# A change to a kernel

A Trainium2 kernel in Tile. Each change is traced through the code before it is run; then its result is given, and at the end why.

## The inputs

From the reference program:

~~~python
D_MODEL = 1024
BATCH = 1
SEQ = 512
DEPTH = 1
GRID_W = 64
CTX_LEN = 256
D_A = D_MODEL
HEAD_A = 64
H_A = D_A // HEAD_A
R_W = 64
R_A = 64
R_G = 128
SHIFT_W = 3
GN_EPS = 64e-5
D_B = D_MODEL
CHUNK = 128
G_B = 8
C_B = D_B // G_B
N_EXP = 16
CAP_FACTOR = 2
D_FF = 2 * D_MODEL
N_RWKV = 3 * D_A + 2 * R_W + 2 * R_A + R_G
N_IN = N_RWKV + 2 * D_B + 2 * D_MODEL
ALPHA = (2 * DEPTH) ** 0.25
BETA = (8 * DEPTH) ** -0.25
LN_EPS = 1e-5
_first_inputs = first_inputs
_narrow_inputs = first_inputs
DEPTH_2 = 2
N_EVEN = (DEPTH_2 + 1) // 2
N_ODD = DEPTH_2 // 2
EPS = 1e-6
DA_HEADS = 4
DA_HEAD_DIM = 64
DA_WIDTH = DA_HEADS * 2 * DA_HEAD_DIM
Q_BLOCK = 128
T5_BUCKETS = 32
T5_MAX_DIST = 128
LRU_WIDTH = D_MODEL // 2
LRU_BLOCKS = 8
LRU_BLOCK = LRU_WIDTH // LRU_BLOCKS
CONV_W = 4
CONV_PAD = (2, 1)
LRU_C = 8.0
EVEN_IN = 4 * DA_WIDTH + 2 * LRU_WIDTH
EVEN_MIX = DA_WIDTH + LRU_WIDTH
NA_HEADS = 16
NA_HEAD_DIM = 64
NA_WIDTH = NA_HEADS * NA_HEAD_DIM
NA_WIN_R = 8
NA_WIN_C = 16
def setup_inputs(seed=0):
    out = dict(first_inputs(seed))
    for name, value in second_inputs(seed + 1).items():
        if name != "x":
            out[name + "_2"] = value
    return out
def setup_inputs(seed=0):
    import zlib
    import numpy as np
    out = dict(_drawn_inputs(seed))
    spreads = {}
    factors = {'ada_b_2': 6.959,
     'norm_g_2': 8.0,
     'final_g_2': 8.519,
     't5_table_2': 8.0,
     'da_lam_2': 8.0,
     'da_subln_g_2': 8.0,
     'lru_conv_b_2': 8.0,
     'lru_w_a_2': 3.358,
     'lru_b_a_2': 47.69,
     'lru_b_x_2': 8.0,
     'na_rpb_2': 8.0}
    for name, (base, spread) in spreads.items():
        noise = np.random.default_rng([zlib.crc32(name.encode()), seed]).standard_normal(out[name].shape)
        drawn = base * np.exp(spread * noise) if base else spread * noise
        out[name] = __import__('jax').numpy.asarray(drawn.astype(out[name].dtype))
    for name, factor in factors.items():
        out[name] = (out[name] * factor).astype(out[name].dtype)
    return out
~~~

## The kernel

This version passes the check below. Parts that the changes do not touch are left out, as marked.

~~~python
import math
from collections import deque
from contextlib import ExitStack
import numpy as np
import concourse.bacc as _bacc
import concourse.bass as bass
import concourse.tile as _tile
from concourse import mybir
from concourse.bass_utils import run_bass_kernel_spmd as _run
F32 = mybir.dt.float32
F32R = mybir.dt.float32r
F16 = mybir.dt.float16
# ... lines 13 to 21 left out
ALPHA = 2.0 ** 0.25
# ... lines 23 to 27 left out
def _consts():
    f = np.float32
    out = {}
    ident = np.eye(128, dtype=f)
# ... lines 32 to 96 left out
    for n, nm in enumerate(("lru_w_a_2", "lru_w_x_2")):
# ... lines 98 to 119 left out
    kk = np.arange(256)
# ... lines 121 to 128 left out
    A = dict(_consts())
# ... lines 130 to 168 left out
def ap_of(view, free):
    return bass.AP(view.tensor, view.offset, [list(view.ap[0])] + [list(f) for f in free])
class K:
    def __init__(self, tc, A, dbg=None):
        self.tc = tc
        self.nc = tc.nc
        self.A = A
# ... lines 176 to 180 left out
    def pool(self, ctx, name, bufs=1, space=None, side=None):
        if side is not None:
            return ctx.enter_context(self.tc.tile_pool(name=name, bufs=bufs, side=side))
        if space is None:
            return ctx.enter_context(self.tc.tile_pool(name=name, bufs=bufs))
        return ctx.enter_context(self.tc.tile_pool(name=name, bufs=bufs, space=space))
    def mm(self, out, lhsT, rhs, start=True, stop=True):
        self.queue(self.nc.tensor.matmul(out, lhsT, rhs, start=start, stop=stop))
        n = math.prod(rhs.shape[1:])
        self.work += max(n * (4 if rhs.dtype == F32 else 1) * lhsT.shape[0] / 128, 48) + 24
    def tp(self, out, in_):
        self.queue(self.nc.tensor.transpose(out, in_, self.cb["ident"]))
        self.work += 280
    def queue(self, ins):
        if self.in_order:
            if self.last is not None:
# ... lines 197 to 217 left out
                nc.vector.scalar_tensor_tensor(t, t, -0.5, x, ALU.mult, ALU.mult)
            nc.vector.scalar_tensor_tensor(out if it == 2 else y, t, 1.5, y, ALU.add, ALU.mult)
    def ln_stats(self, pool, xs, n, eps, tag):
        nc = self.nc
        mv = pool.tile([128, n, 2], F32, name=tag + "mv", tag=tag + "mv")
# ... lines 223 to 229 stand in the diff
        rs = pool.tile([128, n], F32, name=tag + "rs", tag=tag + "rs")
        self.rsqrt(pool, rs, ve, n, tag)
        return mv, rs
    def setup(self, ctx):
        nc, A = self.nc, self.A
        self.per = per = self.pool(ctx, "per")
        cb = per.tile([128, 391], F32, name="cb")
        nc.sync.dma_start(cb, A["c_base"])
        self.cb = {k: cb[:, a:b] for k, (a, b) in CB.items()}
        self.sc = per.tile([128, 8, 32], F32, name="sc")
        with self.tc.tile_pool(name="cvp", bufs=1) as cp:
# ... lines 241 to 243 left out
            nc.scalar.activation(th, cv, AF.Tanh, scale=0.5)
# ... lines 245 to 250 left out
    def rowcast(self, pst, tag, dst, src, idx):
        nc = self.nc
        for h in range(2):
            p = pst.tile([128, 4, 128], F32, "rowc", tag)
            for c in range(4):
                self.mm(p[:, c, :], src[idx(4 * h + c)].to_broadcast([128, 128]), self.cb["ident"])
            nc.scalar.copy(dst[:, 512 * h:512 * h + 512], p.rearrange("p a b -> p (a b)"))
    def layer_norm(self, pool, X, g, b, tag):
        nc = self.nc
        mv, rs = self.ln_stats(pool, [X[:, i, :] for i in range(4)], 4, 1e-5, tag)
        for i in range(4):
            v = X[:, i, :]
            nc.vector.tensor_scalar(v, v, mv[:, i, 0:1], rs[:, i:i + 1], ALU.subtract, ALU.mult)
# ... lines 264 to 289 stand in the diff
    def mods(self, pool, ps, src, blocks, dst, boff, ptag):
        nc = self.nc
        for b in blocks:
            w = pool.tile([128, 8, 512], F32, name="adaw", tag="adaw")
            nc.sync.dma_start(w, src[:, 512 * b:512 * (b + 1)].rearrange("(k p) f -> p k f", p=128))
# ... lines 295 to 301 left out
            for i in range(4):
                self.mm(q[:, i, :], s[:, 128 * i:128 * (i + 1)], self.cb["msel"])
            bb = self.adab[:, boff + 4 * b:boff + 4 * b + 4].unsqueeze(2).to_broadcast([128, 4, 4])
            nc.vector.tensor_tensor(dst[:, 4 * b:4 * b + 4, :], q, bb, ALU.add)
    def mods1(self, pool, ps, src, b, S, ptag):
        nc = self.nc
        p = ps.tile([128, 128], F32, "adap1", ptag)
        cols = src[:, 128 * b:128 * (b + 1)].rearrange("(k p) f -> p k f", p=128)
        for h in range(2):
            w = pool.tile([128, 4, 128], F32, name="adaw1", tag="wst")
# ... lines 312 to 314 left out
        nc.scalar.copy(S, p)
    def mods4(self, ps, S, dst, off, ptag):
        q = ps.tile([128, 4, 4], F32, "adaq4", ptag)
        for i in range(4):
            self.mm(q[:, i, :], S[:, i, :], self.cb["msel"])
        self.nc.vector.tensor_tensor(dst, q, self.adab[:, off:off + 4].unsqueeze(2).to_broadcast([128, 4, 4]), ALU.add)
def body(tc, A, out, dbg=None, upto="all"):
    with ExitStack() as ctx:
# ... lines 323 to 325 left out
        if got is None or upto in ("sgu", "rwkv"):
            return
        xp = k.pool(ctx, "x1p")
        X1 = xp.tile([128, 4, 1024], F32, name="X1")
        H = [xp.tile([128, 8, 512], F32R, name=f"hh{i}") for i in range(2)]
        pst = ps2(k.pool(ctx, "ps2", 1, PSUM), dict(c=4, b=2, g=2))
        st = t2(k, ctx, pst, X1, H, *got, upto)
        if st is not None:
            t3(k, pst, X1, H, out, st, upto)
# ... lines 335 to 338 left out
        p, kk, c = i
        return self.tiles[kk // 4][p, kk % 4, c]
def drain(gen):
    while True:
        try:
            next(gen)
        except StopIteration as e:
            return e.value
def t1(k, ctx, upto):
    nc, A, tc = k.nc, k.A, k.tc
    with ExitStack() as c1:
# ... lines 350 to 353 left out
        pst = ps2(k.pool(c1, "ps1", 1, PSUM))
        HX = [hp.tile([128, 8, 512], F32R, name=f"hx{i}") for i in range(2)]
        wp = k.pool(c1, "wp", 3)
        sp = k.pool(c1, "small", 1)
# ... lines 358 to 366 left out
        def wload(src, n=128, pool=None):
            pool = pool or wp
            H, L = [], []
            for a in (0, 4):
                wl = pool.tile([128, 4, n], F32R, name="wl", tag="wl")
                wh = pool.tile([128, 4, n], F32R, name="wh", tag="wh")
                w = pool.tile([128, 4, n], F32, name="wst", tag="wst")
                nc.sync.dma_start(w, src[:, a:a + 4])
                nc.scalar.copy(wh, w)
                nc.gpsimd.tensor_tensor(wl, w, wh.bitcast(F32), ALU.subtract)
                H.append(wh)
                L.append(wl)
            return Cut(H), Cut(L)
        def gemm3(p, L, R, ls, rs):
            seq = ((0, 0), (0, 1), (1, 0))
            for kk in range(8):
                for n, (a, b) in enumerate(seq):
                    k.mm(p, L[a][ls(kk)], R[b][rs(kk)], kk == 0 and n == 0, kk == 7 and n == 2)
        sl = lambda kk: (slice(None), kk, slice(None))
        def zsteps(ci, c=True, W=None):
            W = W or wload(A["wz"][ci])
# ... lines 388 to 418 left out
        px, pc = zchunk(0)
# ... lines 420 to 423 left out
        px, pc = zchunk(1)
# ... lines 425 to 428 left out
        nc.scalar.activation(SG, SG, AF.Tanh, scale=0.5)
# ... lines 430 to 435 left out
        with k.tc.tile_pool(name="cst", bufs=2) as cst:
            for j in range(8):
                for q in range(2):
                    W = wload(A["wz"][3 + 3 * j + q])
# ... lines 440 to 450 left out
def t1_h(k, pst, HX, HC):
    nc, A = k.nc, k.A
    with ExitStack() as c2:
        ap = k.pool(c2, "adap", 2)
        xp = k.pool(c2, "xp", 1)
        sp = k.pool(c2, "sp", 2)
# ... lines 457 to 463 left out
        for (src, n, H, ci) in ((ct, 2, HC, 1), (xt, 4, HX, 0)):
            mv, rs = k.ln_stats(sp, [src[:, i, :] for i in range(n)], n, 1e-5, f"l{n}")
# ... lines 466 to 479 left out
def t1_sgu(k, pst, zchunk, wload, HX, YS):
    nc, A = k.nc, k.A
    with ExitStack() as c2:
        up = k.pool(c2, "up")
        wvp = k.pool(c2, "wvp", 3)
        sp = k.pool(c2, "usp", 2)
        U = up.tile([128, 8, 512], F32, name="U")
        V = up.tile([128, 4, 1024], F32, name="V")
        rows = up.tile([128, 2, 1024], F32, name="srows")
# ... lines 489 to 493 left out
        for q in range(4):
            W = wload(A["wzv"][q], 256, wvp)
# ... lines 496 to 502 left out
        mv, rs = k.ln_stats(sp, [V[:, i, :] for i in range(4)], 4, 1e-5, "ls")
# ... lines 504 to 519 left out
def t1_rwkv(k, ctx, ch, pst, wp, zsteps, wload, shift, L, YS, YA, GD, PC, upto):
    nc, A = k.nc, k.A
    cb = k.cb
    CH = ExitStack()
    with CH as c2:
# ... lines 525 to 530 left out
        with k.tc.tile_pool(name="mlt", bufs=1) as mp:
# ... lines 532 to 541 left out
        sp = k.pool(c2, "rs", 2)
# ... lines 543 to 558 left out
        SL = [slice(0, 4), slice(4, 8)]
# ... lines 560 to 567 left out
        def weights(j, t):
            js = slice(128 * j, 128 * j + 128)
            for nm, shp, src in (("wa2", [128, 2, 128], A["wa2"][:, :, js]), ("g2", [128, 128], A["g2"][:, js])):
                t[nm] = tp.tile(shp, F32, name=nm, tag=nm, bufs=2)
# ... lines 572 to 579 left out
        def load_k2(j, t):
            pss = pst.tile([128, 6, 2], F32, "ss", "g")
            for i in range(6):
                k.mm(pss[:, i, :], t["sq"][:, 128 * i:128 * i + 128], cb["hsel"])
            ss = sp.tile([128, 12], F32, name="ss", tag="ss")
            nc.vector.tensor_scalar(ss, pss.rearrange("p a b -> p (a b)"), 1e-12, None, ALU.max)
            t["rs"] = rs = sp.tile([128, 12], F32, name="rskk", tag="rskk")
            k.rsqrt(sp, rs, ss, 12, "rk")
            yield 0
        def load_k3(j, t):
            kt, rs = t["k"], t["rs"]
            t["kk"] = kk = tp.tile([128, 768], F32, name="kk", tag="kk", bufs=2)
# ... lines 592 to 622 left out
        def prep(j, t, part, free):
# ... lines 624 to 645 left out
            for s in range(2):
                nc.scalar.activation(sig[:, s, :], pw[s][:, 0, :], AF.Tanh, scale=0.5,
                                     bias=L["a0h"][:, 2 + dirs[s], j:j + 1])
            th = gp.tile([128, 2, 256], F32, name="th", tag="th")
            for s in range(2):
                nc.scalar.activation(th[:, s, :], pw[s][:, 1, :], AF.Tanh, scale=0.5,
                                     bias=L["a0h"][:, dirs[s], j:j + 1])
# ... lines 653 to 660 left out
            E = EP[env["ng"] % 3]
# ... lines 662 to 670 left out
            for h, (a, b) in enumerate(HALF):
# ... lines 672 to 674 left out
                nc.vector.scalar_tensor_tensor(bq, sv(th[a:b]), 1.0, winh(t["kk"], (a, b)), ALU.add, ALU.mult)
                eng.tensor_tensor(kq, sv(kd[a:b]), winh(t["k"], (a, b)), ALU.mult)
                if x:
                    sf = dirs.index(0)
                    ws = slice(256 * sf, 256 * sf + 256)
# ... lines 680 to 684 left out
            def late():
                W = g["W"] = gp.tile([128, 8, 2, 128], F32, name="W", tag="W", bufs=3)
# ... lines 687 to 694 left out
                    eng.tensor_tensor(wv[:, :, :, 0:64], winh(t["kk"], (a, b)), eview(0, 2), ALU.mult)
# ... lines 696 to 698 left out
                LS = g["LS"] = gp.tile([128, 2, 8, 64], F32, name="LS", tag="LS", bufs=3)
# ... lines 700 to 707 left out
                AM = g["AM"] = gp.tile([128, 8, 128], F32, name="AM", tag="AM", bufs=3)
# ... lines 709 to 739 left out
                    t["Y"] = gp.tile([128, 8, 64], F32, name="Y", tag="Y", bufs=2)
# ... lines 741 to 748 left out
        def invert(g, s):
# ... lines 750 to 752 left out
            TT = g["TT"]
# ... lines 754 to 762 left out
            for lv in range(1, 6):
# ... lines 764 to 766 left out
                P = gp.tile([128, 4, 64], F16, name="P", tag=f"P{s}")
# ... lines 768 to 770 left out
                X = gp.tile([128, 2, 4, 64], F16, name="XX", tag=f"XX{s}", bufs=2)
# ... lines 772 to 798 left out
        def chain(j, t, g, part):
            R = t["RX"] if part else t["RC"]
            E, W, AM, LS, TT = g["E"], g["W"], g["AM"], g["LS"], g["TT"]
            for i in range(4):
# ... lines 803 to 820 left out
                if not last:
                    SD = sp.tile([128, 2, 64], F32, name="SD", tag="SD", bufs=1)
                    for s in range(2):
                        col = 1 if dirs[s] else 64
                        for h, (a, b) in enumerate(HALF):
                            nc.scalar.activation(SD[a:b, s, :], R[a:b, us[s], h, :], AF.Copy,
                                                 scale=E[a:b, us[s], col:col + 1])
# ... lines 828 to 848 left out
                    p = pst.tile([128, 2, 64], F32, "ss", "c")
# ... lines 850 to 876 left out
        def finish1(j, t):
            Y = t["Y"]
# ... lines 879 to 887 left out
            rs = sp.tile([128, 8], F32, name="grs", tag="grs")
# ... lines 889 to 891 left out
        def finish2(j, t):
            Y = t["Y"]
# ... lines 894 to 922 left out
                f = wp.tile([128, 4, 128], F32, name="wst", tag="wst").rearrange("p a b -> p (a b)")
# ... lines 924 to 927 left out
        def branch(wn, R, n, cs, g, acc):
            for c in cs:
                W = wload(A[wn][c])
# ... lines 931 to 933 left out
                    f = wp.tile([128, 4, 128], F32, name="wst", tag="wst").rearrange("p a b -> p (a b)")
# ... lines 935 to 946 left out
        def rows(ctx_, nm, n):
            return [ctx_.enter_context(k.tc.tile_pool(name=nm + str(i), bufs=1, side="right"))
                    .tile([128, n, 512], F32R, name=f"{nm}r{i}") for i in range(2)]
        def branch_b(j, t):
            ch.close()
            with ExitStack() as cs:
                R = rows(cs, "wb", 8)
# ... lines 954 to 967 left out
        def mod1(b):
            while pend:
                k.mods4(pst, *pend.pop(), "g")
            if b % 4 == 0:
                env["S"] = tp.tile([128, 4, 128], F32, name="adas4", tag="adas4")
            c = b - 32
            src, n = (A["ada1"], 16 + b) if b < 32 else (A["ada2"][c // 24], c % 24)
# ... lines 975 to 1105 left out
def t2(k, ctx, pst, X1, MG, R7, PC, upto):
    nc, A, tc = k.nc, k.A, k.tc
    cb = k.cb
    R7, c7 = R7
    with ExitStack() as c1:
# ... lines 1111 to 1116 left out
            w = ring[-1].tile([128, 4096], F32, name="ew", tag="ew")
# ... lines 1118 to 1123 left out
        XN = [m.rearrange("p c (i t) -> p i c t", i=4) for m in MG]
        r = {}
        with ExitStack() as c2:
            merge(k, c2, pst, rp, X1, MG, XN, R7, PC, r)
# ... lines 1128 to 1132 left out
        mp = c1.enter_context(tc.tile_pool(name="moe", bufs=1, side="right"))
        sp = c1.enter_context(tc.tile_pool(name="msp2", bufs=2, side="right"))
        XE, SL = {}, {}
        gt = mp.tile([128, 1024], F32, name="gt2")
        GC = mp.tile([128, 16], F32, name="GC")
        aff = mp.tile([128, 4, 16], F32, name="affk")
# ... lines 1139 to 1141 left out
        def slots(q):
            SL[q] = mp.tile([128, 4, 256], F32R, name="SL", tag="SL", bufs=2)
# ... lines 1144 to 1148 left out
        def gather(q):
            XE[q] = mp.tile([128, 8, 256], F32, name="XE", tag="XE", bufs=2)
            for c in range(8):
# ... lines 1152 to 1155 left out
                nc.scalar.activation(XE[q][:, c, :], p, AF.Identity, scale=sc2[:, c:c + 1],
                                     bias=k.mod[:, 24 + c, 0:1])
        def scatter_rows(g):
            S = []
            SF = SL[g // 2].bitcast(F32)
            o = 128 * (g % 2)
            for n in range(2):
                p = pst.tile([128, 512], F32, "sa", "b")
                for i in range(4):
                    ts = slice(128 * i, 128 * i + 128)
                    if n == 0:
                        nc.tensor.transpose(p[:, ts], SF[:, i, o:o + 128], cb["ident"])
                        continue
                    for h in range(2):
                        k.mm(p[64 - 64 * h:128 - 64 * h, ts],
                             SF[:, i, o + 64 * h:o + 64 * h + 64], cb["ident"])
                S.append(sp.tile([128, 512], F32R, name="S", tag=f"S{n}", bufs=1))
                (nc.scalar.copy, nc.vector.tensor_copy)[n](S[n], p)
# ... lines 1174 to 1178 left out
                        k.mm(pg[64 * h:64 * h + 64, n, 0:1], SF[:, i, o + 64 * n:o + 64 * n + 64], aff[:, i, e:e + 1],
                             i == 0, i == 3)
            nc.vector.tensor_copy(GC[:, 2 * g:2 * g + 2], pg[:, :, 0])
            return S
        slots(0)
# ... lines 1184 to 1199 stand in the diff
            for q in range(2):
                ph = []
                for wn in ("e1", "e3"):
                    p = pst.tile([128, 512], F32, "ph", "c")
                    for b in range(2):
                        fs = slice(1024 * q + 512 * b, 1024 * q + 512 * b + 512)
                        w = wtile(A[wn][e][:, fs], 8)
                        for kk in range(8):
                            k.mm(p[64 * b:64 * b + 64, :], XE[e // 4][:, kk, es], w[:, kk, :], kk == 0, kk == 7)
                    ph.append(p)
                hid = sp.tile([128, 512], F32, name="hid", tag="hid", bufs=1)
                nc.scalar.activation(hid, ph[0], AF.Silu)
                nc.vector.tensor_tensor(hid, hid, ph[1], ALU.mult)
                pt = pst.tile([128, 4, 128], F32, "pt", "b")
                for c in range(4):
                    nc.tensor.transpose(pt[:, c, :], hid[:, 128 * c:128 * c + 128], cb["ident"])
# ... lines 1216 to 1220 left out
                if q == 0 and e % 2 == 0:
                    S = scatter_rows(e // 2)
            if e == 11:
                cr.close()
                t3_consts(k, sp.tile([128, 512], F32, name="t3c", tag="hid", bufs=1))
            if e == 12:
                rows = mp.tile([128, 8, 256], F32, name="l2rows", tag="XE", bufs=2)
                rows = rows.rearrange("p (a b) n -> p a (b n)", a=2)
                nc.sync.dma_start(rows, A["rows"][4:6].unsqueeze(0).to_broadcast([128, 2, 1024]))
            py = pst.tile([128, 512], F32, "py", "b")
# ... lines 1231 to 1238 left out
            if lo == 0:
                Y = [[sp.tile([128, 512], F32R, name=f"Y{a}{b}", tag=f"Y{a}{b}", bufs=1) for b in range(2)]
                     for a in range(2)]
            yf = sp.tile([128, 512], F32, name="yf", tag="yf", bufs=1)
            for h in range(2):
                o = 64 * (h ^ lo)
                r_ = slice(o, o + 64)
                nc.vector.scalar_tensor_tensor(yf[r_, :], py[r_, :], GC[r_, e:e + 1], gt[r_, 512 * h:512 * h + 512],
                                               ALU.mult, ALU.mult)
                nc.scalar.copy(Y[0][h][r_, :], yf[r_, :])
# ... lines 1249 to 1284 stand in the diff
    cb = k.cb
    rw = rp.tile([128, 8, 16], F32, name="rw")
    cr = rp.tile([128, 320], F32, name="cr")
    nc.sync.dma_start(rw, A["rw"])
    nc.sync.dma_start(cr, A["c_route"])
# ... lines 1290 to 1293 left out
    wp = c2.enter_context(tc.tile_pool(name="wop", bufs=2, side="right"))
    W7 = [wp.tile([128, 8, 128], F32R, name=f"w7{i}", bufs=1) for i in range(2)]
    WO = [[wp.tile([128, 8, 512], F32R, name=f"wo{h}{i}", bufs=1) for i in range(2)] for h in range(2)]
    def wsplit(n, dst, src):
        f = wp.tile([128, 512], F32, name="wof", tag="wof", bufs=3)
        f = f.rearrange("p (c n) -> p c n", n=dst[0].shape[-1]) if len(dst[0].shape) > 2 else f
        nc.sync.dma_start(f, src)
        nc.scalar.copy(dst[0], f)
        (nc.vector, nc.gpsimd)[n % 2].tensor_tensor(dst[1], f, dst[0].bitcast(F32), ALU.subtract)
# ... lines 1303 to 1306 left out
    for a in (0, 4):
        wsplit(a // 4, [w[:, a:a + 4] for w in W7], A["wa"][a:a + 4, :, 7, :].rearrange("c p n -> p c n"))
    parts = [part(c) for c in range(4)]
    def wo_half(h):
        for kk in range(8):
            wsplit(kk, [w[:, kk, :] for w in WO[h]], A["wo"][128 * kk:128 * kk + 128, 512 * h:512 * h + 512])
    wo_half(0)
    nc.sync.dma_start(X1, A["x"].rearrange("(n p) d -> p n d", p=128))
    rows = wp.tile([128, 2, 1024], F32, name="l1rows", bufs=1)
    nc.sync.dma_start(rows, A["rows"][2:4].unsqueeze(0).to_broadcast([128, 2, 1024]))
    gt = wp.tile([128, 1024], F32, name="gt1", bufs=1)
    k.rowcast(pst, "c", gt, k.mod, lambda c: (slice(None), 16 + c, slice(0, 1)))
    wo_half(1)
    pb = pst.tile([128, 16], F32, "rb", "b")
    for kk in range(8):
# ... lines 1322 to 1325 left out
    for c in range(8):
# ... lines 1327 to 1333 left out
        nc.scalar.activation(MG[0][:, c, :], th, AF.Copy, scale=0.5)
        nc.vector.scalar_tensor_tensor(MG[1][:, c, :], th, 0.5, MG[0][:, c, :].bitcast(F32), ALU.mult, ALU.subtract)
    def logits(i, xf):
        pl = pst.tile([128, 16], F32, "rl", "g")
        hT = wp.tile([128, 8, 128], F32, name="hT", tag="hT")
        for a in (0, 4):
            p = pst.tile([128, 4, 128], F32, "h2t", "b")
            for kk in range(4):
                nc.tensor.transpose(p[:, kk, :], xf[:, 128 * (a + kk):128 * (a + kk) + 128], cb["ident"])
            nc.scalar.copy(hT[:, a:a + 4, :], p)
        for kk in range(8):
# ... lines 1345 to 1347 left out
    for i in range(4):
        ts = slice(128 * i, 128 * i + 128)
        for h in range(2):
            hs = slice(512 * h, 512 * h + 512)
# ... lines 1352 to 1369 left out
def affinity(k, pst, rp, r):
    nc = k.nc
    cb = k.cb
# ... lines 1373 to 1385 left out
        nc.tensor.transpose(pt[:, 128 * i:128 * i + 128], aff[:, i, :], cb["ident"])
# ... lines 1387 to 1394 left out
    for i in range(4):
        nc.tensor.transpose(pm[:, i, :], wk[:, 128 * i:128 * i + 128], cb["ident"][0:16, 0:16])
# ... lines 1397 to 1405 left out
def split2(k, hi, lo, src, scale=None):
    nc = k.nc
    if scale is None:
        nc.scalar.copy(hi, src)
        nc.vector.tensor_tensor(lo, src, hi.bitcast(F32), ALU.subtract)
    else:
        nc.scalar.activation(hi, src, AF.Copy, scale=scale)
        nc.vector.scalar_tensor_tensor(lo, src, scale, hi.bitcast(F32), ALU.mult, ALU.subtract)
def t3_consts(k, tmp):
    nc, A = k.nc, k.A
# ... lines 1416 to 1437 left out
def rstd(k, pool, ss, tag):
    nc = k.nc
    s = pool.tile([128, 1], F32, name="n3s", tag=tag + "s")
    nc.vector.tensor_reduce(s, ss, AX.X, ALU.add)
    nc.vector.tensor_scalar(s, s, 1.0 / 1024, 1e-6, ALU.mult, ALU.add)
    rs = pool.tile([128, 1], F32, name="n3r", tag=tag + "r")
    k.rsqrt(pool, rs, s, 1, tag + "q")
    return rs
def norm_diag(k, pool, ss, n=2):
    dg = pool.tile([128, 128], F32, name="dg", tag="dg", bufs=n)
    k.nc.vector.tensor_scalar(dg, k.cb["ident"], rstd(k, pool, ss, "n3"), None, ALU.mult)
    return dg
def norm_tile(k, pst, hpool, htag, l, X, H, i, dg):
# ... lines 1451 to 1457 stand in the diff
            kk = a + q
            nc.scalar.activation(hf[:, kk, :], p[:, q, :], AF.Identity, scale=k.S1[:, l, kk:kk + 1],
                                 bias=k.mod2[:, l, kk, 2:3])
    hi, lo = (h[:, :, 128 * i:128 * i + 128] for h in H)
    for a, eng in ((0, nc.vector), (4, nc.gpsimd)):
        nc.scalar.copy(hi[:, a:a + 4], hf[:, a:a + 4])
        eng.tensor_tensor(lo[:, a:a + 4], hf[:, a:a + 4], hi[:, a:a + 4].bitcast(F32), ALU.subtract)
class T3:
    def __init__(self, k, ctx, pst):
        self.k, self.pst = k, pst
        self.xs = k.pool(ctx, "dram3", 1, DRAM).tile([512, 1024], F32, name="xsd")
        self.sm = k.pool(ctx, "sm3")
        self.w3 = k.pool(ctx, "w3", 4)
        self.ce = ExitStack()
# ... lines 1472 to 1495 stand in the diff
            self.gemm3(p, W, H, slice(128 * c, 128 * c + 128), slice(None))
            yield c, p
    def row(self, W, H, i):
        p = self.pst.tile([128, 256], F32, "gr", "g")
        self.gemm3(p, H, W, slice(128 * i, 128 * i + 128), slice(None))
# ... lines 1501 to 1506 stand in the diff
        gt = pool.tile([128, 1024], F32, name="gt3", tag="gt3")
# ... lines 1508 to 1522 stand in the diff
        MX = even(k, st, c2, pst, X, H)
        for i in range(4):
            nc.sync.dma_start(X[:, i, :], st.xs.rearrange("(r c) d -> c r d", c=64)[16 * i:16 * i + 16])
        V = k.pool(c2, "oV").tile([128, 4, 1024], F32, name="oV")
        with ExitStack() as c3:
            pp = k.pool(c3, "eproj", 1)
            ss = st.sm.tile([128, 4, 4], F32, name="ss1")
            norm = lambda i: upto != "even" and norm_tile(k, pst, pp, "hf3", 1, X, H, i, st.dg[i])
            W = []
            for h, i in st.project(MX, A["eow"], 0, pp, X, ss):
                if h < 3:
                    continue
                if i == 0:
                    W.append(st.wload(A["ow"][0]))
                st.dg[i] = norm_diag(k, pp, ss[:, i, :], 4)
# ... lines 1538 to 1542 left out
            st.rows(V, W[0], H, 0, 0)
            norm(2)
            st.rows(V, W[0], H, 1, 0)
            norm(3)
            W.append(st.wload(A["ow"][1]))
            for i in range(4):
                if i > 1:
                    st.rows(V, W[0], H, i, 0)
                st.rows(V, W[1], H, i, 1)
        odd(k, st, pst, X, H, MX, V, out)
def even(k, st, c2, pst, X, H):
    nc, A = k.nc, k.A
    cb = k.cb
    ew = iter(range(2, 12))
    wnext = lambda: st.wload(A["ew"][next(ew)])
# ... lines 1558 to 1563 left out
    with st.ce as c3:
        ap, V = st.ap, st.V
# ... lines 1566 to 1574 left out
        for q in range(2):
            for c_, p in chunks(wnext(), H):
                c = 2 * q + c_
                x = lp.tile([128, 512], F32, name="xc", tag="xc", bufs=2)
                nc.scalar.activation(x, p, AF.Identity, scale=cw(2, c), bias=cbias(c))
# ... lines 1580 to 1583 left out
                for d in range(2):
                    for (g, dst, b) in ((0, sa, ba), (1, sx, bx)):
                        z = pst.tile([128, 512], F32, "elg", "b")
                        k.mm(z, wg[:, 8 * g + 4 * d + c, :], x)
                        nc.scalar.activation(dst[:, d, c, :], z, AF.Sigmoid, bias=b(d, c))
# ... lines 1589 to 1591 left out
        def qk(q):
            for c, p in chunks(wnext(), H):
                nc.scalar.activation(Q[:, 2 * q + c, :], p, AF.Copy, scale=0.125)
# ... lines 1595 to 1598 left out
        def gate(dst, q):
            for c, p in chunks(wnext(), H):
                th = dst[:, 2 * q + c, :]
                nc.scalar.activation(th, p, AF.Tanh, scale=0.5)
                nc.vector.scalar_tensor_tensor(th, th, 1.0, p, ALU.add, ALU.mult)
                yield
        def rest():
            yield from qk(1)
# ... lines 1607 to 1612 stand in the diff
            for q in range(2):
                lru(k, lp, sa, sx, d, q)
        MX = []
        by_row = lambda v: v.rearrange("p (r c) -> p r c", r=8)
        place = lambda n: [m[:, n, :].rearrange("p (c r) -> p r c", r=8) for m in MX]
        def mx():
# ... lines 1619 to 1621 left out
            rp = c2.enter_context(k.tc.tile_pool(name="mxr", bufs=1, side="right"))
            MX.extend(rp.tile([128, 8, 512], F32R, name=f"mx{i}") for i in range(2))
        def recurrent(c):
            o = sa[:, 0, c, :]
            nc.vector.tensor_tensor(o, o, GB[:, c, :], ALU.mult)
            split2(k, *place(4 + c), by_row(o), 0.5)
        TB, PT, lgs, late = {}, {}, {}, []
        def logits(h, b):
# ... lines 1630 to 1633 left out
            P = []
            for m in range(2):
                r = slice(64 * m, 64 * m + 64)
# ... lines 1637 to 1642 left out
                nc.scalar.activation(lg, lg, AF.Exp, scale=-1.0, bias=mx_, accum_out=s[:, m:m + 1])
                P.append(lg)
# ... lines 1645 to 1649 left out
        def turn(h, b):
# ... lines 1651 to 1653 left out
            P = lgs.pop((h, b))
            for c in range(4):
                nc.tensor.transpose(p[:, c, :], P[:, 128 * c:128 * c + 128], cb["ident"])
            nc.scalar.copy(PT[h][:, :, 128 * b:128 * b + 128], p)
        def values(h):
            p = pst.tile([128, 512], F32, "av", "c")
            for c in range(4):
                k.mm(p, V[:, c, 128 * h:128 * h + 128], PT[h][:, c, :], c == 0, c == 3)
# ... lines 1662 to 1664 left out
            nc.scalar.activation(sq, p, AF.Square)
            q = pst.tile([128, 4], F32, "oss", "b")
            for c in range(4):
                k.mm(q[:, c:c + 1], sq[:, 128 * c:128 * c + 128], cb["one1"])
            ms = bp.tile([128, 4], F32, name="oms", tag="oms")
            nc.vector.tensor_scalar(ms, q, 1.0 / 128, 1e-6, ALU.mult, ALU.add)
            rs = bp.tile([128, 4], F32, name="ors", tag="ors")
            k.rsqrt(bp, rs, ms, 4, "orq")
            return O, rs
        def output(h, O, rs):
            q = pst.tile([128, 512], F32, "orb", "b")
            for c in range(4):
                k.mm(q[:, 128 * c:128 * c + 128], rs[:, c:c + 1].to_broadcast([128, 128]), cb["ident"])
            nc.vector.scalar_tensor_tensor(O, O, k.subh, q, ALU.mult, ALU.mult)
            nc.vector.tensor_tensor(O, O, GA[:, h, :], ALU.mult)
            split2(k, *place(h), by_row(O))
        items = [(h, b) for h in range(4) for b in range(4)]
        out = []
# ... lines 1683 to 1689 stand in the diff
            turn(h, b)
            if b == 1 and out:
                output(*out.pop())
            if b == 3:
                if not MX:
                    mx()
                out.append((h, *values(h)))
            if n in (8, 9, 11, 12):
                recurrent((8, 9, 11, 12).index(n))
        output(*out.pop())
    return MX
AHEAD = 2
def softplus_neg(k, tmp, out, lam):
    nc = k.nc
    n = lam.shape[-1]
    ab, u, d, s, s2, acc = (tmp[:, n * i:n * i + n] for i in range(6))
    nc.scalar.activation(ab, lam, AF.Abs)
    nc.scalar.activation(u, ab, AF.Exp, scale=-1.0)
# ... lines 1708 to 1718 left out
def lru(k, lp, sa, sx, d, q):
# ... lines 1720 to 1722 left out
    r, s, t = (lp.tile([128, 2, 512], F32, name=n, tag=n) for n in ("lr", "ls", "lt"))
    for c in range(2):
        n = 4 * d + 2 * q + c
        nc.scalar.activation(v[:, c, :], v[:, c, :], AF.Tanh, scale=k.sp4[:, n:n + 1])
    nc.vector.tensor_scalar(r, v, 1e-36, None, ALU.max)
    nc.scalar.activation(r, r, AF.Ln)
    nc.scalar.activation(s, v, AF.Ln, bias=1.0)
    nc.scalar.activation(r, r, AF.Exp, scale=-0.5)
    nc.scalar.activation(s, s, AF.Exp, scale=-1.0)
# ... lines 1732 to 1740 left out
    for c in range(2):
        o = slice(None, None, -1) if d else slice(None)
        nc.vector.tensor_tensor_scan(g[:, c, o], v[:, c, o], g[:, c, o], 0.0, ALU.mult, ALU.add)
def odd(k, st, pst, X, H, MX, V, out):
    nc, A = k.nc, k.A
    with ExitStack() as c3:
        ap = k.pool(c3, "oat", 2)
        bp = k.pool(c3, "oat2", 2)
        for q in range(2, 4):
            W = st.wload(A["ow"][q])
            for i in range(4):
                st.rows(V, W, H, i, q)
        for q in range(4):
            Q, KK, G = (ap.tile([128, 2, 512], F32, name=n, tag=n) for n in ("oQ", "oK", "oG"))
            for c, p in st.chunks(st.wload(A["ow"][4 + 3 * q]), H):
                nc.scalar.activation(Q[:, c, :], p, AF.Copy, scale=0.125)
            for c, p in st.chunks(st.wload(A["ow"][5 + 3 * q]), H):
                nc.scalar.copy(KK[:, c, :], p)
            for c, p in st.chunks(st.wload(A["ow"][6 + 3 * q]), H):
                nc.scalar.activation(G[:, c, :], p, AF.Tanh, scale=0.5)
# ... lines 1761 to 1766 stand in the diff
        nc.sync.dma_start(fg, A["fin"].unsqueeze(0).to_broadcast([128, 1024]))
        ss = st.sm.tile([128, 4, 4], F32, name="ss2")
        for h, i in st.project(MX, A["oow"], 1, pp, X, ss):
            if h == 3:
                rs = rstd(k, pp, ss[:, i, :], "n2")
                nc.vector.scalar_tensor_tensor(X[:, i, :], X[:, i, :], rs, fg, ALU.mult, ALU.mult)
                nc.sync.dma_start(out.rearrange("(r c) d -> c r d", c=64)[16 * i:16 * i + 16], X[:, i, :])
def neighbours(k, pst, bp, Q, KK, V, G, MX, c):
    nc, A = k.nc, k.A
    av = pst.tile([128, 512], F32, "oav", "b")
    P1, P2 = [], []
    for h in range(2):
        P1.append(pst.tile([128, 2, 256], F32, "ol1", "c"))
        P2.append(pst.tile([128, 384], F32, "ol2", "c"))
    for n, (q0, q1, k0, k1) in enumerate(((64, 192, 0, 256), (192, 320, 128, 384), (320, 448, 256, 512),
                                          (0, 64, 0, 128), (448, 512, 384, 512))):
        for h in range(2):
            r = slice(64 * h, 64 * h + 64)
            o = (P1[h][:, 0, :], P1[h][:, 1, :], P2[h][:, 0:256], P2[h][0:64, 256:384], P2[h][64:128, 256:384])[n]
            k.mm(o, Q[r, q0:q1], KK[r, k0:k1])
    for h in range(2):
        hd = 2 * c + h
        r = slice(64 * h, 64 * h + 64)
        hs = slice(64 * hd, 64 * hd + 64)
# ... lines 1791 to 1793 left out
        L = bp.tile([128, 896], F32, name="oL", tag="oL")
# ... lines 1795 to 1798 left out
        for n, (src, o, w, bo) in enumerate(seg):
            nc.vector.tensor_tensor_reduce(L[:, o:o + w], src, bt[:, bo:bo + w], -1.0, 3e38,
                                           ALU.add, ALU.min, mx[:, n:n + 1])
            nc.scalar.activation(L[:, o:o + w], L[:, o:o + w], AF.Exp, scale=-1.0, bias=mx[:, n:n + 1],
                                 accum_out=s4[:, n:n + 1])
        nc.vector.reciprocal(s4, s4)
        for n, (src, o, w, bo) in enumerate(seg):
            nc.vector.tensor_scalar(L[:, o:o + w], L[:, o:o + w], s4[:, n:n + 1], None, ALU.mult)
        PT = bp.tile([128, 7, 128], F32, name="oPT", tag="oPT")
        for (a, n) in ((0, 4), (4, 3)):
            p = pst.tile([128, 4, 128], F32, "otr", "c")
            for i in range(n):
                nc.tensor.transpose(p[:, i, :], L[:, 128 * (a + i):128 * (a + i) + 128], k.cb["ident"])
# ... lines 1812 to 1815 left out
        for n in range(3):
            o = av[r, 64 + 128 * n:192 + 128 * n]
            k.mm(o, V[:, n, hs], PT[:, 2 * n, :], True, False)
            k.mm(o, V[:, n + 1, hs], PT[:, 2 * n + 1, :], False, True)
        k.mm(av[r, 0:64], V[:, 0, hs], PT[:, 6, 0:64])
        k.mm(av[r, 448:512], V[:, 3, hs], PT[:, 6, 64:128])
    o = bp.tile([128, 512], F32, name="oo", tag="oth")
    nc.vector.tensor_tensor(o, av, G, ALU.mult)
    split2(k, MX[0][:, c, :], MX[1][:, c, :], o, 0.5)
class ps2:
    BUFS = dict(g=2, e=2, b=2, c=1, y=1)
    def __init__(self, pool, bufs=None):
        self.pool = pool
        self.bufs = bufs or self.BUFS
    def tile(self, shape, dt, name, tag):
        return self.pool.tile(shape, dt, name=name, tag=tag, bufs=self.bufs[tag])
# ... lines 1832 to 1842 left out
~~~

## The check

Each version is built for the chip and then run in the instruction-level simulator with its race detector on. The run must end, and the outputs must be finite and agree with the reference within bounds. A version can fail by a data race, a semaphore race, a deadlock, NaN or inf, wrong values, a read of memory that it has not written, or a refusal by the build. The simulator fills memory that was never written with NaN and refuses most reads of bytes that still belong to an earlier tile. Tile gives a tile its slot at its first write; tiles of one tag take their slots in the order in which the code first writes them, while other ready work may be reordered; a deadlock over slots is found when the kernel is built. The race detector takes semaphore waits and drains, with what follows from them, as order. Queue order serves between TensorE's matmuls and transposes, except in the row-tile case below; on another engine it does not order a compute instruction's write after an earlier compute instruction's read, whatever the distance. It also counts as data races, when nothing orders them, two engines on one PSUM bank and 32-partition quadrant, reads included; two matmuls from different row tiles of one tiling mode into one bank and quadrant; and two Pool instructions in which different Q7 cores both read or both write the same 16 partitions, the cores being counted from each operand's start partition. A wait on an engine's compute instruction covers its earlier compute instructions. Most reads of SBUF or PSUM bytes last written under another tensor's name are refused, padding included.

## Change 1, to the kernel above

~~~diff
--- before.py
+++ after.py
@@ -223,7 +223,7 @@
         for i, x in enumerate(xs):
             st = pool.tile([128, 2, 6], F32, name=tag + "st", tag=tag + "st")
             for h in range(2):
-                nc.vector.bn_stats(st[:, h, :], x[:, 512 * h:512 * (h + 1)])
+                nc.vector.bn_stats(st[:, h, :], x[h] if isinstance(x, list) else x[:, 512 * h:512 * (h + 1)])
             nc.vector.bn_aggr(mv[:, i, :], st)
         ve = pool.tile([128, n], F32, name=tag + "ve", tag=tag + "ve")
         nc.vector.tensor_scalar(ve, mv[:, :, 1], eps, None, ALU.add)
@@ -264,26 +264,21 @@
             if g is not None:
                 nc.vector.tensor_tensor(v, v, g, ALU.mult)
                 nc.gpsimd.tensor_tensor(v, v, b, ALU.add)
-    def ln_scale(self, pool, v, tag):
-        mv, rs = self.ln_stats(pool, [v], 1, 1e-5, tag)
+    def ln_scale(self, pool, halves, tag):
+        mv, rs = self.ln_stats(pool, [halves], 1, 1e-5, tag)
         nm = pool.tile([128, 1], F32, name=tag + "nm", tag=tag + "nm")
         self.nc.vector.scalar_tensor_tensor(nm, mv[:, 0, 0:1], -1.0, rs, ALU.mult, ALU.mult)
         return rs, nm
-    def ln_apply(self, out, v, rs, nm, act=False):
-        nc = self.nc
-        for h in range(2):
-            hs = slice(512 * h, 512 * h + 512)
-            if h == 0 or act:
-                nc.scalar.activation(out[:, hs], v[:, hs], AF.Identity, scale=rs, bias=nm)
-            else:
-                nc.vector.tensor_scalar(out[:, hs], v[:, hs], rs, nm, ALU.mult, ALU.add)
     def affine(self, v, g, b):
         for h, eng in enumerate((self.nc.gpsimd, self.nc.vector)):
             hs = slice(512 * h, 512 * h + 512)
             eng.tensor_tensor(v[:, hs], v[:, hs], g[:, hs], ALU.mult)
             eng.tensor_tensor(v[:, hs], v[:, hs], b[:, hs], ALU.add)
     def ln_norm(self, pool, out, v, tag):
-        self.ln_apply(out, v, *self.ln_scale(pool, v, tag))
+        nc = self.nc
+        rs, nm = self.ln_scale(pool, [v[:, 0:512], v[:, 512:1024]], tag)
+        nc.scalar.activation(out[:, 0:512], v[:, 0:512], AF.Identity, scale=rs, bias=nm)
+        nc.vector.tensor_scalar(out[:, 512:1024], v[:, 512:1024], rs, nm, ALU.mult, ALU.add)
     def ln_tile(self, pool, v, g, b, tag):
         self.ln_norm(pool, v, v, tag)
         self.affine(v, g, b)
@@ -1184,16 +1179,13 @@
         gather(0)
         k.rowcast(pst, "c", gt, k.mod, lambda c: (slice(None), 40 + c, slice(0, 1)))
         S = Y = rows = None
-        def add(i, first):
-            for h in range(2):
-                p = pst.tile([128, 512], F32, "pc", "g")
-                for n in range(2):
-                    k.mm(p, S[h][:, 128 * i:128 * i + 128], Y[n][h], n == 0, n == 1)
-                a = X1[:, i, 512 * h:512 * h + 512]
-                if first:
-                    nc.vector.scalar_tensor_tensor(a, a, ALPHA, p, ALU.mult, ALU.add)
-                else:
-                    nc.vector.tensor_tensor(a, a, p, ALU.add)
+        def scatter(i, h, tag, x=None):
+            p = pst.tile([128, 512], F32, "pc", tag)
+            for n in range(2):
+                k.mm(p, S[h][:, 128 * i:128 * i + 128], Y[n][h], n == 0, n == 1 and x is None)
+            if x is not None:
+                k.mm(p, cb["ident"], x, False, True)
+            return p
         for e in range(16):
             es = slice(64 * (e % 4), 64 * (e % 4) + 64)
             HT = sp.tile([128, 16, 64], F32, name="HT", tag="HT")
@@ -1249,36 +1241,51 @@
                 nc.gpsimd.tensor_tensor(Y[1][h][r_, :], yf[r_, :], Y[0][h][r_, :].bitcast(F32), ALU.subtract)
             if lo == 0:
                 continue
-            for i in range(4 if e < 15 else 0):
-                add(i, e == 1)
+            if e == 15:
+                break
+            for i in range(4):
+                for h in range(2):
+                    p = scatter(i, h, "g")
+                    a = X1[:, i, 512 * h:512 * h + 512]
+                    if e == 1:
+                        nc.vector.scalar_tensor_tensor(a, a, ALPHA, p, ALU.mult, ALU.add)
+                    else:
+                        nc.vector.tensor_tensor(a, a, p, ALU.add)
         cw.close()
         st = T3(k, ctx, pst)
-        W = [st.wload(A["ew"][q]) for q in range(2)]
+        ws = st.wfetch(A["ew"][0])
+        W = []
+        sums = {}
+        j = mp.tile([128, 8, 256], F32, name="sqj", tag="XE", bufs=2).rearrange("p a b -> p (a b)")
         def stage(n, i):
             x = X1[:, i, :]
             if n == 0:
-                add(i, False)
-                st.ln[i] = k.ln_scale(sp, x, "l2")
+                sums[i] = [scatter(i, h, "c", x[:, 512 * h:512 * h + 512]) for h in range(2)]
+                st.ln[i] = k.ln_scale(sp, sums[i], "l2")
             elif n == 1:
-                k.ln_apply(x, x, *st.ln[i], True)
+                for h in range(2):
+                    nc.scalar.activation(x[:, 512 * h:512 * h + 512], sums[i][h], AF.Identity, scale=st.ln[i][0],
+                                         bias=st.ln[i][1])
                 k.affine(x, rows[:, 0, :], rows[:, 1, :])
                 k.dump(f"x2_{i}", x)
                 nc.sync.dma_start(st.xs[128 * i:128 * i + 128, :], x)
             elif n == 2:
-                ss = sp.tile([128, 2], F32, name="ss0", tag="ss0")
-                for h in range(2):
-                    j = sp.tile([128, 512], F32, name="sqj", tag="hid", bufs=1)
-                    nc.scalar.activation(j, x[:, 512 * h:512 * h + 512], AF.Square, accum_out=ss[:, h:h + 1])
+                ss = sp.tile([128, 1], F32, name="ss0", tag="ss0")
+                nc.scalar.activation(j[:, 0:1024], x, AF.Square, accum_out=ss)
                 st.dg[i] = norm_diag(k, sp, ss)
             elif n == 3:
                 norm_tile(k, pst, mp, "SL", 0, X1, MG, i, st.dg[i])
             elif upto != "t2":
-                st.rows(st.V, W[0], MG, i, 0)
-                st.rows(st.V, W[1], MG, i, 1)
+                for q in range(2):
+                    st.rows(st.V, W[q], MG, i, q)
         for s in range(8):
             for n in range(4, -1, -1):
                 if 0 <= s - n < 4:
                     stage(n, s - n)
+            if s == 1:
+                W.append(st.wsplit(ws))
+            if s == 2:
+                W.append(st.wload(A["ew"][1]))
     return None if upto == "t2" else st
 def merge(k, c2, pst, rp, X1, MG, XN, R7, PC, r):
     nc, A, tc = k.nc, k.A, k.tc
@@ -1451,7 +1458,7 @@
     nc = k.nc
     hf = hpool.tile([128, 4, 256], F32, name="hf3", tag=htag, bufs=2).rearrange("p a (b t) -> p (a b) t", t=128)
     for a in (0, 4):
-        p = pst.tile([128, 4, 128], F32, "h3", "c")
+        p = pst.tile([128, 4, 128], F32, "h3", "b")
         for q in range(4):
             k.mm(p[:, q, :], X[:, i, 128 * (a + q):128 * (a + q) + 128], dg)
         for q in range(4):
@@ -1472,24 +1479,31 @@
         ctx.enter_context(self.ce)
         self.ap = k.pool(self.ce, "eat")
         self.V = self.ap.tile([128, 4, 512], F32, name="V")
-        self.ln, self.dg = {}, {}
-    def wload(self, src):
+        self.ln, self.dg, self.begun = {}, {}, []
+    def wfetch(self, src):
+        ws = []
+        for a in (0, 4):
+            ws.append(self.w3.tile([128, 4, 256], F32, name="wst", tag="wst", bufs=2))
+            self.k.nc.sync.dma_start(ws[-1], src[:, a:a + 4])
+        return ws
+    def wsplit(self, ws):
         nc = self.k.nc
         Hs, Ls = [], []
-        for a in (0, 4):
+        for w in ws:
             wl = self.w3.tile([128, 4, 256], F32R, name="wl", tag="wl")
             wh = self.w3.tile([128, 4, 256], F32R, name="wh", tag="wh")
-            w = self.w3.tile([128, 4, 256], F32, name="wst", tag="wst", bufs=2)
-            nc.sync.dma_start(w, src[:, a:a + 4])
             nc.scalar.copy(wh, w)
             nc.gpsimd.tensor_tensor(wl, w, wh.bitcast(F32), ALU.subtract)
             Hs.append(wh)
             Ls.append(wl)
         return Cut(Hs), Cut(Ls)
-    def gemm3(self, p, Lh, R, ls, rs):
-        for kk in range(8):
+    def wload(self, src):
+        return self.wsplit(self.wfetch(src))
+    def gemm3(self, p, Lh, R, ls, rs, kks=range(8), start=True, stop=True):
+        for kk in kks:
             for n, (a, b) in enumerate(((0, 0), (0, 1), (1, 0))):
-                self.k.mm(p, Lh[a][:, kk, ls], R[b][:, kk, rs], kk == 0 and n == 0, kk == 7 and n == 2)
+                self.k.mm(p, Lh[a][:, kk, ls], R[b][:, kk, rs], start and kk == kks[0] and n == 0,
+                          stop and kk == kks[-1] and n == 2)
     def chunks(self, W, H):
         for c in range(2):
             p = self.pst.tile([128, 512], F32, "gm", "g")
@@ -1501,6 +1515,12 @@
         return p
     def rows(self, V, W, H, i, q):
         self.k.nc.scalar.copy(V[:, i, 256 * q:256 * q + 256], self.row(W, H, i))
+    def begin(self, tag):
+        i = len(self.begun)
+        p = self.pst.tile([128, 256], F32, "gr", tag)
+        W, MX, kks = self.first
+        self.gemm3(p, MX, W, slice(128 * i, 128 * i + 128), slice(None), kks, stop=False)
+        self.begun.append(p)
     def project(self, MX, src, l, pool, dst, ss):
         k = self.k
         nc = k.nc
@@ -1508,15 +1528,21 @@
         k.rowcast(self.pst, "b", gt, k.mod2[:, l], lambda c: (slice(None), 16 + c, slice(2, 3)))
         for h in range(4):
             hs = slice(256 * h, 256 * h + 256)
-            W = self.wload(src[h])
+            W = self.wload(src[h]) if h else self.first[0]
             for i in range(4):
-                p = self.row(W, MX, i)
+                if h or i >= len(self.begun):
+                    p = self.row(W, MX, i)
+                else:
+                    p = self.begun[i]
+                    kks = [q for q in range(8) if q not in self.first[2]]
+                    self.gemm3(p, MX, W, slice(128 * i, 128 * i + 128), slice(None), kks, start=False)
                 t = pool.tile([128, 256], F32, name="prt", tag="prt", bufs=2)
                 nc.vector.tensor_tensor(t, p, gt[:, hs], ALU.mult)
                 nc.vector.tensor_tensor(dst[:, i, hs], dst[:, i, hs], t, ALU.add)
                 j = pool.tile([128, 256], F32, name="prj", tag="prj", bufs=2)
                 nc.scalar.activation(j, dst[:, i, hs], AF.Square, accum_out=ss[:, i, h:h + 1])
                 yield h, i
+        self.begun = []
 def t3(k, pst, X, H, out, st, upto):
     nc, A, tc = k.nc, k.A, k.tc
     with ExitStack() as c2:
@@ -1607,6 +1633,9 @@
             for q in range(2):
                 yield from gate(GB, q)
                 yield from gate(GA, q)
+            st.first = st.wload(A["eow"][0]), MX, (4, 5, 6, 7, 0, 1)
+            while True:
+                yield
         drain(qk(0))
         fill = rest()
         for d in range(2):
@@ -1683,7 +1712,9 @@
         for n in range(16 + AHEAD):
             if n < 16:
                 logits(*items[n])
-            next(fill, None)
+            next(fill)
+            if n in (12, 14, 15, 16):
+                st.begin("g" if n < 15 else "c")
             if n < AHEAD:
                 continue
             h, b = items[n - AHEAD]
@@ -1761,6 +1792,7 @@
                 nc.vector.scalar_tensor_tensor(G[:, c, :], G[:, c, :], 1.0, p, ALU.add, ALU.mult)
             for c in range(2):
                 neighbours(k, pst, bp, Q[:, c, :], KK[:, c, :], V, G[:, c, :], MX, 2 * q + c)
+    st.first = st.wload(A["oow"][0]), MX, range(8)
     with ExitStack() as c3:
         pp = k.pool(c3, "oproj", 1)
         fg = pp.tile([128, 1024], F32, name="fg")
~~~

### Trace

1. Inventory, in the diff's order.
 - `ln_stats`: an entry may be a list of two halves.
 - `ln_scale`/`ln_norm`: `ln_apply` is folded in.
 - `add` becomes `scatter(i, h, tag, x)`; with `x` an F32 matmul `ident` x `x` ends the PSUM group.
 - Last expert: sums stay in PSUM tag "c"; `j` moves to `mp` tag "XE"; `ss` is [128,1]; `wfetch` before the loop over s, `wsplit` at s = 1 and `wload` at s = 2.
 - `norm_tile`: tag "c" to "b".
 - `T3`: `wfetch`, `wsplit`, `gemm3` with `kks`, `begin`, and `project` finishing `begun` tiles.
 - `even`: `rest()` sets `st.first` and then yields for ever; `begin` runs at n = 12, 14, 15, 16.
 - `odd`: `st.first` for `oow` with `range(8)`.

2. `ln_stats`: do both kinds of entry work? `ln_norm` and stage 0 pass `[halves]`, so x is a list and `x[h]` is a [128,512] operand. The other callers pass APs and take the old slice. VectorE may read one PSUM tensor input, and `bn_stats` has one. The statistics match.

3. `scatter` with `x`. Group: (S0,Y0) start, (S0,Y1) no stop, then `k.mm(p, cb["ident"], x, False, True)`. Output is 512 fp32, one 2 KiB bank, and each tile has its own bank. The sum is SᵀY + x, equal to the old `a + p` at e = 15, since `ALPHA` was applied at e = 1. The Trainium skill says bits set by the first matmul make the later ones add, and the first one covers the whole tile, so the identity matmul adds over all of it.

4. Slots of "c" (4). At s = 0 sums[0] takes 2. At s = 1, n = 1 runs first and reads sums[0]; then n = 0 takes 2 more. At s = 2, sums[2] takes the two from sums[0], whose readers are already traced. At s = 3, sums[3] takes those of sums[1]. `norm_tile` uses "b" and `rows` uses "g", so no cycle forms. The writes of `x` by the activation follow the matmul read of `x` through the PSUM result itself.

5. `j` under tag "XE", bufs 2. Order of first writes: XE[0] to XE[3], rows (e = 12), j. XE[2] is last read at e = 11, so rows gets a slot; XE[3] is last read at e = 15, so j gets the other at stage 2. [128,8,256] matches the tag's size. `j[:, 0:1024]` is written and never read. `rstd` reduces a [128,1], which gives the same number. Closed by the order of the expert loop.

6. Weights. `wfetch` takes both "wst" slots. `wsplit` at s = 1 reads both, and `wload` at s = 2 reuses them. `W[0]` and `W[1]` are first needed at stage 4, s = 4. wl/wh hold 2 + 2 of 4 slots. Nothing is read before it exists.

7. `gemm3` flags. For kks = (4,5,6,7,0,1), start holds only at kk = 4, n = 0, and `stop=False`. In `project` the remainder is [2,3] with `start=False`, and stop comes at kk = 3, n = 2. All eight products are covered. `self.begun = []` runs when the consuming loop exhausts the generator, so the second `project` uses `row` throughout.

8. Is `st.first` set before n = 12? `wnext` serves indices 2 to 11: x 2, qk(0) 2, qk(1) 2, gates 4, ten in all. Each `gate` yields twice, so 8. `qk(1)` plausibly yields 4, its last lines being left out. Then calls n = 0..11 consume twelve yields and the call at n = 12 reaches `st.first = ...`. The fit is exact if qk yields once per chunk. `MX` is filled by `mx()` at b == 3 of head 0, n = 5, so the captured list holds both tiles by then.

9. Which rows of `MX` are written when `begin` runs? `output(0)` runs at item (1,1), n = 7, writing row 0. `output(1)` runs at item (2,1), n = 11, writing row 1. `recurrent` writes row 4 + c: n = 8 row 4, n = 9 row 5, n = 11 row 6, n = 12 row 7.

10. At n = 12 the order in the loop body is `logits(*items[12])`, `next(fill)`, `if n in (12, 14, 15, 16): st.begin(...)`, then `turn`, and only at the end `if n in (8, 9, 11, 12): recurrent(...)`. So `begin` with i = 0 is traced before `recurrent(3)`. Its `gemm3` runs kk = 7 and reads `MX[0][:, 7, 0:128]` and `MX[1][:, 7, 0:128]`. Does any other line write row 7 earlier? The writers printed for even's `MX` are `place(4 + c)` in `recurrent` and `place(h)` in `output`, h ≤ 3. Only `recurrent(3)` covers row 7. Tile turns program order into dependencies: the read comes first, and the later write merely waits for it as a write after a read. Scheduling cannot lift the write over it. Thus three matmuls read bytes that nothing has written under that name, on every schedule. They are either NaN fill or bytes of a closed tile.

11. The other begins, at n = 14, 15, 16, come after `recurrent(3)` and read rows 4 to 7, 0, 1, all written. Rows 2 and 3 are left to `project`, after `output(2)` at n = 15 and the final `output(3)`.

12. Could a slot deadlock be met first at build? From n = 14 both "g" slots are held, and from n = 16 two of the four "c". The printed later users are `values` (one "c", one "b") and `output` ("b"), then `rowcast` "b". After n = 12 no `chunks` remain. The tags in `logits` and `turn` are left out, so a "g" there is not excluded but nothing shown points to it.

13. `odd`: `st.first` loads after `c3` closes; `w3` belongs to the outer context, and `begun` is empty, so `project` uses `row` with that W. This agrees with the earlier behaviour.

14. Weighing. The certain fault is step 10: row 7 of `MX` is read by the first `begin` one program position too early. The possible slot cycle of step 12 rests on unseen lines. The forecast is a refused read of unwritten or foreign bytes.

Verdict before the run: it reads memory that it has not written, or goes out of bounds (chance of passing: 4 in 100).

### Result

The version read memory that it had not written, or went out of bounds.

~~~text
RuntimeError: Attempt to read data for sbuf tensor mx0_25847 (id: 2713) accessed memory that's potentially conflicting with
  - sx_25099 (line 1600, 
~~~

## Trying a fix

Step 10 found it: the message's `mx0_25847` is `MX[0]`, whose unwritten row 7 overlaps `sx_25099` (line 1600; the rest is cut). The first `begin` has to follow `recurrent(3)`. Starting it at n = 13 supplies that without touching `kks` or holding a slot longer.

~~~diff
--- before.py
+++ after.py
@@ -1714,5 +1714,5 @@
                 logits(*items[n])
             next(fill)
-            if n in (12, 14, 15, 16):
+            if n in (13, 14, 15, 16):
                 st.begin("g" if n < 15 else "c")
             if n < AHEAD:
~~~

At n = 13 rows 4 to 7 are traced through `recurrent` and rows 0 and 1 through `output` at n = 7 and 11, for all four `begin` calls. `st.first` is set by then. The tags stay g, g, c, c and no slot is taken earlier, so no new slot cycle arises. The remaining risk is a second fault, hidden so far, in `project` or in the left-out lines of the later layer. Chance of passing: 90 in 100.

The patched version passed the check.

The run confirms that starting the first `begin` at n = 13 is enough; the patched version was not run on a chip. The patch cures the fault: all rows in `(4, 5, 6, 7, 0, 1)` are written before that read. It gives up one iteration of lead for the first tile and keeps all four early starts. The message names no row, so "unwritten row 7" comes from the code. The first run bears out that `st.first` "is set by then": that version was built, and its `begin` at n = 12 reads `self.first`, which no printed line sets before `rest()` does. That the first `begin` "has to follow `recurrent(3)`" holds for `kks` as it stands; a first part without row 7, with that row left to `project`, would not need it.

## Why change 1 failed

The deciding rule, from the check, is that most reads of bytes last written under another tensor's name are refused, as this matmul read was; Tile keeps a read written before a write in that order. Before the change the only matmuls that read `MX` were those of `project`, after `even` had returned with every row written.

A chip would be harmed (not run): the row-7 products of the first 128 columns of `MX` (grid columns 0 to 15) would come from stale bytes, and `project` adds only kk 2 and 3, never redoing kk = 7.

The trace in hindsight. The forecast was right. Step 10 decided it, with step 9's write times, which recount correctly. Step 10 left open "either NaN fill or bytes of a closed tile"; the message settles it as bytes of a closed tile. Step 8 rested on the left-out lines of `qk` for its 4 yields; the first version was built with a `begin` at n = 12 that reads `self.first`, so `st.first` was set by then, which agrees with that count. Step 12's doubt about a slot cycle also rested on left-out tags; a deadlock over slots is found when the kernel is built, and both versions were built, so neither has such a cycle.

To carry over. When part of an accumulation is started early inside a software-pipelined loop, list for each contraction row the iteration and the position within it that writes that row, and compare it with the early read, including within the same iteration.
